# A change to a kernel

A Trainium2 kernel in raw Bass. Each change is traced through the code before it is run; then its result is given, and at the end why.

## The inputs

From the reference program:

~~~python
D_MODEL = 1024
BATCH = 1
SEQ = 512
DEPTH = 1
GRID_W = 64
CTX_LEN = 256
NA_HEADS = 8
NA_HEAD_DIM = 64
NA_WIDTH = NA_HEADS * NA_HEAD_DIM
NA_KH = 8
NA_KW = 16
NA_QB_W = 16
NA_KB_W = NA_QB_W + NA_KW
NA_NCB = GRID_W // NA_QB_W
HG_HEADS = 4
HG_DK = 128
HG_WIDTH = HG_HEADS * HG_DK
HG_CHUNK = 64
MIX_WIDTH = NA_WIDTH + HG_WIDTH
IN_COLS = 3 * NA_WIDTH + 5 * HG_WIDTH
PEER_HEADS = 8
PEER_NKEYS = 128
PEER_EXPERTS = PEER_NKEYS * PEER_NKEYS
PEER_TOPK = 16
PEER_DQ = 256
PEER_BLOCK = 128
N_MOD = 6
EPS = 1e-6
DEPTH_2 = 2
BLOCK = 128
RET_HEADS = 4
RET_DIM = 128
SB_HEADS = 8
SB_DIM = 64
DIFF_HEADS = 8
DIFF_DIM = 64
REL_BUCKETS = 32
REL_MAX_DIST = 128
D_FF = 2816
CONV_W = 3
ALPHA = (2 * DEPTH_2) ** 0.25
BETA = (8 * DEPTH_2) ** -0.25
LN_EPS = 1e-5
ROPE_BASE = 10000.0
RET_W = RET_HEADS * RET_DIM
SB_W = SB_HEADS * SB_DIM
EVEN_IN = 4 * RET_W + 3 * SB_W
EVEN_SPLITS = [RET_W, 2 * RET_W, 3 * RET_W, 4 * RET_W, 4 * RET_W + SB_W, 4 * RET_W + 2 * SB_W]
def setup_inputs(seed=0):
    out = dict(first_inputs(seed))
    for name, value in second_inputs(seed + 1).items():
        if name != "x":
            out[name + "_2"] = value
    return out
def setup_inputs(seed=0):
    import zlib
    import numpy as np
    out = dict(_drawn_inputs(seed))
    spreads = {}
    factors = {'b_mod': 4.555,
     'norm1': 4.495,
     'norm2': 13.128,
     'na_rpb': 8.0,
     'hg_lb': 4.556,
     'hg_norm': 5.717,
     'lam_q1_2': 8.0,
     'lam_k1_2': 8.0,
     'lam_q2_2': 42.44,
     'lam_k2_2': 33.528,
     'subln_g_2': 27.516,
     'conv_b_2': 6.339}
    for name, (base, spread) in spreads.items():
        noise = np.random.default_rng([zlib.crc32(name.encode()), seed]).standard_normal(out[name].shape)
        drawn = base * np.exp(spread * noise) if base else spread * noise
        out[name] = jnp.asarray(drawn.astype(out[name].dtype))
    for name, factor in factors.items():
        out[name] = (out[name] * factor).astype(out[name].dtype)
    return out
~~~

## The kernel

This version passes the check below. Parts that the changes do not touch are left out, as marked.

~~~python
from contextlib import ExitStack
import concourse.bass as bass
import numpy as np
from concourse import mybir
F32 = mybir.dt.float32
F32R = mybir.dt.float32r
U32 = mybir.dt.uint32
U8 = mybir.dt.uint8
ALU = mybir.AluOpType
ACT = mybir.ActivationFunctionType
AX = mybir.AxisListType
P = 128
D = 1024
KT = D // P
S = 512
C = 256
GRID_W, ROWS = 64, 8
NA_HEADS, NA_KH, NA_KW, QB, KB = 8, 8, 16, 16, 32
NCB = GRID_W // QB
KC0 = [min(max(QB * b - NA_KW // 2, 0), GRID_W - KB) for b in range(NCB)]
DR, DC = 2 * NA_KH - 1, 2 * NA_KW - 1
BIAS_W = KB + QB
HG_HEADS, HG_UNIT = 4, 128
PEER_HEADS, NKEYS, TOPK = 8, 128, 16
SLOTS = PEER_HEADS * TOPK
TT = S // P
RET_HEADS, SB_HEADS, DIFF_HEADS = 4, 8, 8
D_FF = 2816
FT = D_FF // P
DEPTH_2 = 2
ALPHA = (2 * DEPTH_2) ** 0.25
LAM_INIT = 0.8 - 0.6 * float(np.exp(-0.3 * 1))
EPS, LN_EPS = 1e-6, 1e-5
MASKED = -1e30
LN_MIN = 2.0 ** -63
LN_EXP, SILU = "natural_log_exp_and_others", "silu_and_others"
BLK = 8
NSLOT = 4
NROW = 8
PARTS = [(0, 16 * a, 16 * b) for a, b in ((0, 1), (1, 2), (2, 4), (4, 8))] + [(j, 0, SLOTS) for j in range(1, TT)]
EXP_AT = [0, 4, 16, 36, 94, 184, 312]
EARLY, EARLY_IN_WQ, EARLY_FROM = 24, 20, 5
COPY_ROWS = 256
COPIES = 2 * NKEYS * NKEYS // COPY_ROWS
POOL_COPIES = NA_HEADS // 2 * NCB + 12
SECTIONS = [("mod1", 16), ("q", 4), ("k", 4), ("v", 4), ("hq", 4), ("zf", 4), ("zb", 4), ("i", 4), ("g", 4),
# ... lines 47 to 50 left out
FIRST, NCHUNK = {}, 0
# ... lines 52 to 65 left out
WHOLE = [(FIRST[_name], dict(SECTIONS)[_name]) for _name in ("mod1", "mod2", "mod3")]
def nth_split(c):
    return c - sum(n for first, n in WHOLE if first < c)
# ... lines 69 to 73 left out
NORM_FROM = {name: KT * j for j, name in enumerate(("h1", "hc", "h2", "x2", "x3", "x4", "x5", "out"))}
PARAMS = [("norm1", KT), ("norm2", KT), ("norm_f", KT), ("b_mod", 48), ("hg_lb", 16), ("hg_norm", HG_HEADS),
# ... lines 76 to 78 left out
PCOL, NPAR = {}, 0
# ... lines 80 to 82 left out
def build(nc, t):
    ctx = ExitStack()
    place = {}
    with ctx:
        def sb(name, shape, dt=F32):
            x = ctx.enter_context(nc.sbuf_tensor(name, shape, dt))
            n = int(np.prod(shape[1:])) * (1 if dt == U8 else 4)
            place[name] = (nc.sbuf_base - n, list(shape))
            return x
        def over(name, dt, shape=None, column=0):
            offset, whole = place[name]
            return nc.alloc_sbuf_tensor_at(f"{name}_{'r' if dt == F32R else 'f'}{column}", shape or whole, dt,
                                           offset=offset + 4 * column)
        def sem(name):
            return ctx.enter_context(nc.semaphore(name))
        RING = sb("RING", [P, NSLOT, BLK * P])
        RHI = sb("RHI", [P, NSLOT, BLK * P], F32R)
        XL, XC = sb("XL", [P, KT, S]), sb("XC", [P, KT, C])
        HL, HC = sb("HL", [P, KT, S]), sb("HC", [P, KT, C])
        AR = sb("AR", [P, 30720])
        PAR = sb("PAR", [P, NPAR])
        IDN, ONES = sb("IDN", [P, P]), sb("ONES", [P, P])
        IDN_R = sb("IDN_R", [P, P], F32R)
        MOD = sb("MOD", [P, 48, 2])
        CS = sb("CS", [P, 2 * KT + 30])
        A1, A2 = sb("A1", [P, KT, 2]), sb("A2", [P, KT])
        STAT = sb("STAT", [P, S])
        SMALL = sb("SMALL", [P, 256])
        RLO, HL_R, HC_R, XC_R = (over(n, F32R) for n in ("RING", "HL", "HC", "XC"))
        RHI_F = over("RHI", F32)
        PS = ctx.enter_context(nc.psum_tensor("PS", [P, 8 * 512], F32))
        PEER_UV = nc.dram_tensor("peer_uv", (NKEYS * NKEYS, 2 * D), F32, kind="Internal").ap()
        def bank(b, a=0, n=512):
            return PS[:, b * 512 + a:b * 512 + a + n]
        def ar(a, n):
            return AR[:, a:a + n]
        def par(name):
            a, n = PCOL[name]
            return PAR[:, a:a + n]
        s_in = sem("inputs_landed")
        w_landed = [sem(f"chunk_landed{j}") for j in range(NSLOT)]
        chunk_used = sem("chunk_used")
        phase = sem("phase_done")
        dve_step, act_step, pool_step = sem("vector_step"), sem("scalar_step"), sem("gpsimd_step")
        w_high, w_split = sem("chunk_high_parts"), sem("chunk_split")
        x_split = sem("activations_split")
        norm_out = sem("norm_out")
        s_out = sem("output_written")
        def barrier(eng, n):
            eng.drain().then_inc(phase, 1)
            eng.wait_ge(phase, 4 * n)
        def passing(eng, n):
            eng.drain().then_inc(phase, 1)
        class Steps:
            def __init__(self, eng, s):
                self.eng, self.s, self.n = eng, s, 0
            def done(self, ins):
                ins.then_inc(self.s, 1)
                self.n += 1
            def wait(self):
                self.eng.wait_ge(self.s, self.n)
        def weights(pe, c):
            pe.wait_ge(w_landed[c % NSLOT], 16 * (c // NSLOT + 1))
        def part(ring, c, a, n):
            return ring[:, c % NSLOT, a:a + n]
        def three_passes(out, stationary, moving, pe, start, stop):
            (sh, sl), (mh, ml) = stationary, moving
            pe.matmul(out, sh, mh, start=start, stop=False)
            pe.matmul(out, sh, ml, start=False, stop=False)
            return pe.matmul(out, sl, mh, start=False, stop=stop)
        QT = ar(0, 2048).rearrange("p (a b) -> p a b", a=4)
        KL = ar(2048, 2048).rearrange("p (a b) -> p a b", a=4)
        KC = ar(4096, 1024).rearrange("p (a b) -> p a b", a=4)
        V = ar(5120, 5120).rearrange("p (a b) -> p a b", a=10)
        HQ = ar(10240, 2048)
        Z = [ar(12288, 3072), ar(15360, 3072)]
        IV = ar(18432, 3072).rearrange("p (a b) -> p a b", a=6)
        G = ar(21504, 2048).rearrange("p (a b) -> p a b", a=4)
        VW = ar(12288, 4096).rearrange("p (a b) -> p a b", a=4)
        VC = ar(16384, 1024).rearrange("p (a b) -> p a b", a=4)
        MIX = ar(23552, 4096).rearrange("p (a b) -> p a b", a=8)
        EW = ar(27648, 3072)
        SQ = ar(0, 6144)
        def parts_at(a, n=KT):
            return over("AR", F32R, [P, n, S], a)
        over_mix = parts_at(23552)
        H1S, HCS, H2S = (over_mix, HL_R), (XC_R, HC_R), (parts_at(8192), parts_at(12288))
        MIXS, X2S, X4S = (parts_at(8192), over_mix), (over_mix, HL_R), (parts_at(16384), parts_at(20480))
        XFS = (parts_at(22528), parts_at(26624))
        FACTS = (parts_at(0, FT), parts_at(FT * S, FT))
        SB_CONST = over("AR", F32R, [P, 3, P])
        SBW = 1280
        SBS = [[over("AR", F32R, [P, SBW], 512 + SBW * (2 * j + x)) for x in range(2)] for j in range(2)]
        STRIPS = [[over(n, F32R, [P, 4, S], a) for n, a in x] for x in ((("XC", 0), ("HC", 0)),
                                                                        (("AR", 12288), ("AR", 14336)))]
        FULL = ar(FT * S, FT * S).rearrange("p (a b) -> p a b", a=FT)
        def rotary(eng, steps, src, dst, tmp):
            x1, x2 = (src.rearrange("p (n x) s -> p x n s", x=2)[:, x] for x in range(2))
            y1, y2 = (dst.rearrange("p (n x) s -> p x n s", x=2)[:, x] for x in range(2))
            cos, sin = (c.unsqueeze(1).to_broadcast([P, 2, S]) for c in (COS, SIN))
            ta, tb = (tmp[:, 1024 * j:1024 * j + 1024].rearrange("p (n s) -> p n s", n=2) for j in range(2))
            for y, c1, c2, op in ((y1, cos, sin, ALU.subtract), (y2, sin, cos, ALU.add)):
                eng.tensor_tensor(ta, x1, c1, ALU.mult)
                steps.done(eng.tensor_tensor(tb, x2, c2, ALU.mult))
                steps.wait()
                steps.done(eng.tensor_tensor(y, ta, tb, op))
                steps.wait()
        def unit(d, j, h):
            n = [4, 5, 0, 1, 2, 3][j] if d == 0 else [5, 4, 3, 2, 1, 0][j]
            return (TT * h + n if n < TT else 4 * TT + 2 * h + n - TT), n
        def slot(d, j):
            return (TT - 1 if d == 0 else 0) if j == 0 else unit(d, j + 1, 0)[1]
        HLF, HCF, XCF = (x[:].rearrange("p k s -> p (k s)") for x in (HL, HC, XC))
        BT = EW.rearrange("p (h k m) -> p h k m", h=NA_HEADS, k=NA_KH)
        HM = HLF[:, 3072:3584].bitcast(U8)
        MROWS = [ar(8192, 512), EW[:, 2048:2560], STAT[:]]
        def row_of(x, n):
            return x[32 * (n % 4):32 * (n % 4) + 32, P * (n % 16 // 4):P * (n % 16 // 4) + P]
        def turned_rows(b):
            return bank(b).rearrange("p (n x) -> p n x", x=32)[:, :, 0:2]
        NP_ = [HLF[:, 512 * j:512 * j + 512] for j in range(4)]
        NPT = [HLF[:, 2048 + 512 * j:2560 + 512 * j] for j in range(2)]
        NBM = [HCF[:, 256 * j:256 * j + 256] for j in range(4)]
        NA_STEPS = NA_HEADS // 2 * NCB
        HALVES = [slice(0, 64), slice(64, P)]
        NEGMAX, ROWSUM, ROWINV = (SMALL[:, 32 * j:32 * j + 32] for j in range(3))
        B = HLF[:, 0:3072]
        QE, AT, QK = [ar(0, 2048), ar(2048, 2048)], [ar(4096, 2048), ar(6144, 2048)], ar(8192, 2048)
        SS = [x.rearrange("p (h n v) -> p h n v", h=HG_HEADS, n=TT) for x in (XCF, HCF)]
        EB = [SMALL[:, 128 + 24 * d:152 + 24 * d] for d in range(2)]
        HG_BLOCKS = (4, 5, 0, 1, 2, 3)
        LB, OML = SMALL[:, 176:184], SMALL[:, 184:192]
        HT = ar(0, 4096).rearrange("p (a b) -> p a b", a=TT)
        KEYS = ar(4096, 2048).rearrange("p (a b) -> p a b", a=16)
        Q2 = ar(6144, 2048).rearrange("p (a b) -> p a b", a=4)
        SCALL = ar(16384, 2048 * TT).rearrange("p (t a b) -> p t a b", t=TT, a=16)
        SC = [SCALL[:, j] for j in range(TT)]
        SC2 = ar(24576, 2048).rearrange("p (a b) -> p a b", a=16)
        V16 = ar(26624, 256).rearrange("p (a b) -> p a b", a=16)
        I16 = ar(26880, 256).bitcast(U32).rearrange("p (a b) -> p a b", a=16)
        I16F = ar(27136, 256)
        TOP = ar(27392, 128).rearrange("p (a b) -> p a b", a=8)
        POS, POSH, POSL = (ar(27520 + 128 * j, 128).bitcast(U32) for j in range(3))
        POSHF, POSLF, SEL1, SEL2, EXPV = (ar(27904 + 128 * j, 128) for j in range(5))
        SUMV = ar(28544, 8)
        IDX = XCF[:, 0:512].bitcast(U32)
        GATE, RAW, GA = XCF[:, 512:1024], XCF[:, 1024:1536], XCF[:, 1536:2048]
        ROWS_UV = [ar(4096 + 2 * D * j, 2 * D) for j in range(6)] + [
            RHI_F[:, 2 * j:2 * j + 2, :].rearrange("p a b -> p (a b)") for j in range(2)]
        SC2_FIRST = HCF[:, 0:1024].rearrange("p (a b) -> p a b", a=8)
        WEIGHT = HCF[:, 1152:1664]
        EARLY_ROWS = [ar(28672, 2 * D), ar(24576, 2 * D), HLF[:, 0:2 * D], HLF[:, 2 * D:4 * D]]
        NEARLY = len(EARLY_ROWS)
        NSCALED = 6
        SCALED = [ar(28672 + D * j, D) for j in range(2)] + [HLF[:, D * j:D * j + D] for j in range(4)]
        four = lambda a: ar(a, 2048).rearrange("p (a b) -> p a b", a=4)
        RQ, RK, RG, SBQ, SBK, RV, SV, RQR, RKR = (four(2048 * j) for j in range(9))
        COS, SIN = ar(18432, 512), ar(18944, 512)
        DECAY = four(19456)
        PAST, NPAST, NTRI, NONE = (ar(21504 + 128 * j, 128) for j in range(4))
        SDEC = NP_
        RO = EW[:, 0:2048].rearrange("p (a b) -> p a b", a=4)
        RSQ = HLF[:, 0:2048].rearrange("p (a b) -> p a b", a=4)
        RST = HLF[:, 2048:4096].rearrange("p (a b) -> p a b", a=4)
        SBL, SBP = [HLF[:, 0:SBW], EW[:, 0:SBW]], [HLF[:, SBW:2 * SBW], EW[:, SBW:2 * SBW]]
        SBA = [HLF[:, 2 * SBW:3 * SBW], ar(14336, SBW), ar(14336 + SBW, SBW)]
        SBQ_TURNED, SBK_TURNED = (x.rearrange("p (a b) -> p a b", a=4) for x in (XCF, HCF))
        RT_BANKS = [(0, 1), (2, 7)]
        eight = lambda a: ar(a, 4096).rearrange("p (a b) -> p a b", a=8)
        DQL, DKL = over("AR", F32R, [P, KT, S], 0), over("AR", F32R, [P, KT, S], 4096)
        DK, STRIP = eight(4096), eight(12288)
        DQH = over("AR", F32R, [P, KT, S], 24576)
        DKH = [over("AR", F32R, [P, S], 28672 + S * h)[:] for h in range(4)] + [
            over("HL", F32R, [P, S], 3072 + S * h)[:] for h in range(2)] + [
            over("AR", F32R, [P, S], 16384 + S * h)[:] for h in (6, 7)]
        DLATE = 6
        MIX3S = parts_at(16384), parts_at(20480)
        DO = eight(20480)
        DV = ar(8192, 4096).rearrange("p (a b) -> p a b", a=TT)
        DP = [[x[:, a + 512 * r:a + 512 * r + 512] for r in range(2)] for x, a in ((HLF, 0), (HLF, 1024), (AR, 16384))]
        DWT = [HLF[:, 2048 + 512 * j:2560 + 512 * j] for j in range(2)]
        DNM, DRS, DRI = SMALL[:, 0:64], SMALL[:, 64:128], SMALL[:, 128:192]
        LAMS, NLAM, SUBG = SMALL[:, 192:198], SMALL[:, 198:199], SMALL[:, 199:200]
        DSS = DROOT = SMALL[:, 200:232]
        DJUNK = [STAT[:, P * j:P * j + P] for j in range(TT)]
        DBY_POOL = 7
        s_bt, s_hm, masks_ready = sem("bias_table_landed"), sem("level_masks_landed"), sem("level_masks_ready")
        s_keys, s_even, s_strip = sem("keys_landed"), sem("even_tables_landed"), sem("strips_landed")
        cs_ready, mod_ready = sem("silu_c_ready"), sem("modulation_ready")
        mod_rows, mod_turned = sem("modulation_rows"), sem("modulation_turned")
        par_in, cs_filled = sem("parameters_landed"), sem("silu_c_filled")
        ctx_sq, ctx_sum, ctx_root, ctx_scaled = sem("ctx_sq"), sem("ctx_sum"), sem("ctx_root"), sem("ctx_scaled")
        n1 = {"use": 0, **{k: sem(f"n1_{k}") for k in ("sq", "sum", "root", "scaled")}}
        rms_sems = {k: sem(f"rms_{k}") for k in ("res", "sq", "sum", "root", "scaled")}
        n2, nf = ({"use": j, **rms_sems} for j in range(2))
        ln_sems = {k: sem(f"ln_{k}") for k in ("res", "sq", "sum", "root", "scaled", "mean", "dev")}
        ln = [{"use": j, **ln_sems} for j in range(4)]
        def after(eng, s, key, n, per):
            eng.wait_ge(s[key], s["use"] * per + n)
        v_turned, eye_ready = sem("v_turned"), sem("eye_ready")
        proj = [sem(f"proj{j}_evacuated") for j in range(3)]
        na = {k: sem(f"na_{k}") for k in ("bias", "s", "max", "exp", "p", "t", "pt", "av", "o", "inv")}
        lb_ready = sem("lower_bound_ready")
        hg_sems = {k: sem(f"hg_{k}") for k in ("f", "lf", "ready", "qe", "at", "d", "e", "qk", "a", "p", "kd", "kt",
                                               "kz", "u")}
        hg = [{"use": d, **hg_sems} for d in range(2)]
        ho = {k: sem(f"ho_{k}") for k in ("o", "sq", "sum", "root")}
        wq_evac, ht_full, ht_evac = sem("wq_evacuated"), sem("ht_full"), sem("ht_evacuated")
        pk_s, pk_sc, pk_top, pk_exp, pk_idx = (sem(f"pk_{k}") for k in ("s", "sc", "top", "exp", "idx"))
        uv_copied, uv_copied_late = sem("peer_uv_copied"), sem("peer_uv_copied_late")
        row_landed = [sem(f"row_landed{j}") for j in range(NROW)]
        early_landed = [sem(f"early_row_landed{j}") for j in range(NEARLY)]
        dotted = sem("rows_dotted")
        gelu, weight_ready, gate_ready = sem("gelu"), sem("weight_ready"), sem("gate_ready")
        row_scaled, scaled_used = sem("row_scaled"), sem("scaled_row_used")
        tile_added = sem("tile_added")
        strip_split = sem("strips_split")
        sb_turned = sem("stick_breaking_halves_turned")
        rt = {k: sem(f"rt_{k}") for k in ("s", "d", "av", "o", "sum", "dev", "sq", "var", "root")}
        sb_const = sem("sb_constants_ready")
        st = {k: sem(f"sb_{k}") for k in ("z", "l", "read", "sp", "w", "a", "o", "ev")}
        up_sems = {k: sem(f"up_{k}") for k in ("c", "half", "evac", "sg", "full", "high", "act", "down")}
        up = [{"use": l, **up_sems} for l in range(2)]
        df = {k: sem(f"df_{k}") for k in ("lam", "lams", "lame", "late", "s", "max", "exp", "w", "t", "wt", "av", "o",
                                          "squares", "root", "scaled", "scaled_last", "turned")}
        dv_evac = sem("dv_evacuated")
        def copy_rows(eng, i, done):
            rows, x = slice(COPY_ROWS * (i // 2), COPY_ROWS * (i // 2 + 1)), i % 2
            eng.dma_start(PEER_UV[rows, D * x:D * x + D], t[("peer_u", "peer_v")[x]][rows]).then_inc(done, 16)
        def row(n):
            return EARLY_ROWS[n % NEARLY] if n < EARLY else ROWS_UV[n % NROW]
        def row_signal(n):
            if n < EARLY:
                return early_landed[n % NEARLY], 16 * (n // NEARLY + 1)
            return row_landed[n % NROW], 16 * ((n - EARLY) // NROW + 1)
        def scaled_row(n):
            return row(n)[:, D:2 * D] if n < EARLY else SCALED[n % NSCALED]
        def sum_bank(tt, k):
            return bank(4 - 2 * (tt % 2) + k // 4, P * (k % 4), P)
        nc_block = ctx.enter_context(nc.Block())
        @nc_block.sync
        def _(sp):
            sp.dma_start(PAR[:], t["par"]).then_inc(par_in, 16)
            sp.dma_start(XL[:], t["xl"]).then_inc(s_in, 16)
            sp.dma_start(XC[:], t["xc"]).then_inc(s_in, 16)
            sp.dma_start(IDN[:], t["ident"]).then_inc(s_in, 16)
            sp.dma_start(ONES[:], t["ones"]).then_inc(s_in, 16)
            for c in range(FIRST["rq"]):
                if c >= NSLOT:
                    sp.wait_ge(chunk_used, c - NSLOT + 1)
                sp.dma_start(RING[:, c % NSLOT, :], t["wstream"][c]).then_inc(w_landed[c % NSLOT], 16)
                for i in COPIES_AFTER.get(c, ()):
                    copy_rows(sp, i, uv_copied)
            with sp.Fori(FIRST["rq"] // NSLOT, NCHUNK // NSLOT) as g:
                for j in range(NSLOT):
                    sp.wait_ge(chunk_used, g * NSLOT + (j - NSLOT + 1))
                    sp.dma_start(RING[:, j, :], t["wstream"][g * NSLOT + j]).then_inc(w_landed[j], 16)
            sp.wait_ge(phase, 4 * 17)
            sp.dma_start(t["out"], XL[:]).then_inc(s_out, 16)
            sp.wait_ge(s_out, 16)
        @nc_block.gpsimd
        def _(pool):
            steps = Steps(pool, pool_step)
            late = iter(range(COPIES - POOL_COPIES, COPIES))
            barrier(pool, 1)
            pool.dma_start(BT, t["na_bias"]).then_inc(s_bt, 16)
            barrier(pool, 2)
            pool.dma_start(XCF, t["level_masks"]).then_inc(s_hm, 16)
            pool.wait_ge(s_bt, 16)
            for i in range(2 * NA_STEPS):
                pair, b = divmod(i // 2, NCB)
                h = 2 * pair + i % 2
                off = QB * b - KC0[b]
                if i >= 4:
                    pool.wait_ge(na["s"], i - 3)
                if i % 2 == 0:
                    copy_rows(pool, next(late), uv_copied_late)
                if i % 8 == 3:
                    copy_rows(pool, next(late), uv_copied_late)
                pool.tensor_tensor(NBM[i % 4].rearrange("p (k j) -> p k j", k=NA_KH), BT[:, h, :, QB - off:QB - off + KB],
                                   par("na_mask")[:, KB * b:KB * b + KB].unsqueeze(1).to_broadcast([P, NA_KH, KB]),
                                   ALU.add).then_inc(na["bias"], 1)
            pool.wait_ge(s_hm, 16)
            pool.tensor_copy(HM, XCF).then_inc(masks_ready, 1)
            pool.memset(MROWS[2], 0.0).then_inc(phase, 1)
            pool.wait_ge(phase, 4 * 3)
            for d in range(2):
                s = hg[d]
                pool.memset(AT[d], 0.0).then_inc(s["at"], 1)
                after(pool, s, "ready", 1, 1)
                for y in range(14):
                    m, half = 1 << (y // 2), y % 2
                    if y >= 2:
                        after(pool, s, "qk", y - 1, 14)
                    bv = B[:, 1024 * half:1024 * half + 1024].rearrange("p (n m) -> p n m", m=2 * m)
                    ev = EW[:, 1024 * half:1024 * half + 1024].rearrange("p (n m) -> p n m", m=2 * m)
                    lo, hi = slice(0, m), slice(m, 2 * m)
                    n = 512 // m
                    qs, ks, ref = (hi, lo, bv[:, :, m - 1:m]) if d == 0 else (lo, hi, bv[:, :, m:m + 1])
                    ref = ref.to_broadcast([P, n, m])
                    pool.tensor_tensor(ev[:, :, qs], bv[:, :, qs], ref, ALU.subtract)
                    pool.tensor_tensor(ev[:, :, ks], ref, bv[:, :, ks], ALU.subtract).then_inc(s["d"], 1)
                bu, last = B.rearrange("p (u s) -> p u s", u=24), (P - 1 if d == 0 else 0)
                eu = EW.rearrange("p (u s) -> p u s", u=24)
                for n, b in enumerate(HG_BLOCKS):
                    if n in (2, 4):
                        after(pool, s, "qk", 13 if n == 2 else 14, 14)
                    u = slice(4 * b, 4 * b + 4)
                    pool.tensor_tensor(eu[:, u], bu[:, u, last:last + 1].to_broadcast([P, 4, P]), bu[:, u],
                                       ALU.subtract).then_inc(s["d"], 1)
                barrier(pool, 4 + d)
            for _ in range(4):
                copy_rows(pool, next(late), uv_copied_late)
            barrier(pool, 6)
            pool.dma_start(KEYS, t["keys"]).then_inc(s_keys, 16)
            passing(pool, 7)
            pool.wait_ge(chunk_used, FIRST["out"] + KT)
            for i in late:
                copy_rows(pool, i, uv_copied_late)
            pool.wait_ge(uv_copied, 16 * (COPIES - POOL_COPIES))
            pool.wait_ge(uv_copied_late, 16 * POOL_COPIES)
            for i, (tt, lo, hi) in enumerate(PARTS):
                pool.wait_ge(pk_idx, i + 1)
                for j in range(lo, hi):
                    n = SLOTS * tt + j
                    if n == 2:
                        pool.wait_ge(ht_full, 2 * TT)
                    if n == EARLY:
                        pool.wait_ge(chunk_used, FIRST["wq"] + 16)
                        pool.wait_ge(pk_s, 16)
                    if NEARLY <= n < EARLY:
                        pool.wait_ge(scaled_used, n - NEARLY + 1)
                    if n >= EARLY + NROW:
                        pool.wait_ge(row_scaled, n - NROW + 1)
                    pool.indirect_dma_start(row(n), None, PEER_UV,
                                            bass.IndirectOffsetOnAxis(ap=IDX[:, n:n + 1], axis=0)
                                            ).then_inc(row_signal(n)[0], 16)
            barrier(pool, 8)
            for dst, name in ((COS, "cos"), (SIN, "sin"), (ar(19456, 2048), "decay"), (ar(21504, 512), "sb_masks")):
                pool.dma_start(dst, t[name]).then_inc(s_even, 16)
            barrier(pool, 9)
            pool.wait_ge(proj[1], 8)
            pool.wait_ge(s_even, 64)
            rotary(pool, steps, RK, RKR, HCF)
            barrier(pool, 10)
            for src, turned in ((SBQ, SBQ_TURNED), (SBK, SBK_TURNED)):
                for r, to in zip(HALVES, HALVES[::-1]):
                    pool.dma_start(turned[to], src[r]).then_inc(sb_turned, 16)
            for n in range(11, 15):
                barrier(pool, n)
            pool.dma_start(STRIP, t["strips"]).then_inc(s_strip, 16)
            barrier(pool, 15)
            for h in range(DBY_POOL):
                pool.wait_ge(df["root"], h + 1)
                for ib in range(TT):
                    o = DO[:, h, P * ib:P * ib + P]
                    ins = pool.tensor_scalar(o, o, DROOT[:, TT * h + ib:TT * h + ib + 1], None, ALU.mult)
                ins.then_inc(df["scaled"], 1)
            for n in range(16, 18):
                barrier(pool, n)
        @nc_block.tensor
        def _(pe):
            def split(name, k):
                pe.wait_ge(x_split, SPLIT_FROM[name] + k + 1)
            def parts(c, k):
                return part(RHI, c, P * k, P), part(RLO, c, P * k, P)
            def tile(xs, k, cols=slice(None)):
                return [x[:, k, cols] for x in xs]
            def tiles(c, n, xs, name, to, free, base=0, xs2=None, to2=None, follow=None, lead=None, lag=2):
                together = 3 if base == 0 else 0
                if together:
                    pe.wait_ge(w_split, nth_split(c + together - 1) + 1)
                for k in range(KT if together else 0):
                    if lead is not None:
                        lead(k)
                    split(name, k)
                    for i in range(together):
                        mm = three_passes(to(i), parts(c + i, k), tile(xs, k), pe, k == 0, k == KT - 1)
                        if k == KT - 1:
                            mm.then_inc(chunk_used, 1)
                if together and follow is not None:
                    for i in range(together - lag):
                        follow(i)
                for i in range(together, n):
                    pe.wait_ge(w_split, nth_split(c + i) + 1)
                    b = base + i
                    if b >= 3:
                        if isinstance(free, dict):
                            after(pe, free, "res", b - 2, KT)
                        else:
                            pe.wait_ge(free, b - 2)
                    for k in range(KT):
                        mm = three_passes(to(b), parts(c + i, k), tile(xs, k), pe, k == 0, k == KT - 1)
                    if xs2 is not None:
                        for k in range(KT):
                            mm = three_passes(to2(b), parts(c + i, k), tile(xs2, k), pe, k == 0, k == KT - 1)
                    mm.then_inc(chunk_used, 1)
                    if follow is not None and i >= 2:
                        follow(i - lag)
                if follow is not None:
                    for i in range(n - lag, n):
                        follow(i)
                return base + n
            def token_tiles(c, stationary, first, free, base):
                if free is not None:
                    pe.wait_ge(free, base)
                for j in range(4):
                    pe.wait_ge(w_split, nth_split(c + j) + 1)
                    for i, (xs, cols) in enumerate(stationary):
                        for x in range(2):
                            k = 2 * j + x
                            w = [part(ring, c + j, 512 * x, 512) for ring in (RHI, RLO)]
                            mm = three_passes(bank(first + i), tile(xs, k, cols), w, pe, k == 0, k == KT - 1)
                    mm.then_inc(chunk_used, 1)
                return base + len(stationary)
            def token_columns(n):
                return slice(P * n, P * n + P)
            def total(b, src, ready, n=S, piece=None):
                for k in range(KT):
                    if piece is not None:
                        pe.wait_ge(ready, piece * (k + 1))
                    mm = pe.matmul(bank(b, 0, n), ONES[:], src[:, k, :], start=(k == 0), stop=(k == KT - 1))
                return mm
            squares = ar(0, 4096).rearrange("p (k s) -> p k s", k=KT)
            def add_up(b, x, k, s, ready, total):
                after(pe, s, ready, k + 1, KT)
                mm = pe.matmul(bank(b), ONES[:], x[:, k, :], start=(k == 0), stop=(k == KT - 1))
                if k == KT - 1:
                    mm.then_inc(s[total], 1)
            def rms(s):
                return lambda k: add_up(6, squares, k, s, "sq", "sum")
            def mean(s):
                return lambda k: add_up(6, XL, k, s, "res", "mean")
            def variance(s):
                for k in range(KT):
                    add_up(7, squares, k, s, "sq", "sum")
            def modulation(c, which, b):
                for i in which:
                    weights(pe, c + i)
                for k in range(KT):
                    for i in which:
                        mm = pe.matmul(row_of(bank(b), i), CS[:, 2 * k:2 * k + 32], part(RING, c + i, P * k, P),
                                       start=(k == 0), stop=(k == KT - 1), skip_group_check=True)
                mm.then_inc(chunk_used, len(which))
            def turn_rows(n, b):
                pe.wait_ge(mod_rows, n + 1)
                for j in range(4):
                    mm = pe.transpose(bank(b, P * j, P), MROWS[n][:, P * j:P * j + P], IDN[:])
                mm.then_inc(mod_turned, 1)
            main, side = (lambda i: bank(i % 3)), (lambda i: bank(3 + i % 3, 0, C))
            eyes = IDN_R[:].unsqueeze(1).to_broadcast([P, 4, P])
            def keep_clock(b, n):
                for _ in range(n):
                    pe.matmul(bank(b), IDN_R[:], eyes, start=True, stop=True)
            pe.wait_ge(cs_filled, 1)
            pe.wait_ge(cs_ready, 1)
            for i in range(0, 16, 2):
                modulation(FIRST["mod1"], (i, i + 1), 7)
                if i == 2:
                    pe.wait_ge(s_in, 64)
                    pe.wait_ge(n1["sq"], 1)
                    total(0, SQ[:, 0:4096].rearrange("p (k s) -> p k s", k=KT), None).then_inc(n1["sum"], 1)
                if i == 4:
                    pe.wait_ge(ctx_sq, 1)
                    total(1, SQ[:, 4096:6144].rearrange("p (k s) -> p k s", k=KT), None, C).then_inc(ctx_sum, 1)
            turn_rows(0, 6)
            passing(pe, 1)
            pe.wait_ge(eye_ready, 1)
            keep_clock(5, 16)
            free = proj[0]
            b = tiles(FIRST["q"], 4, H1S, "h1", main, free)
            for k in range(KT):
                split("hc", k)
            for name in ("k", "v"):
                b = tiles(FIRST[name], 4, H1S, "h1", main, free, b, HCS, side)
            b = tiles(FIRST["hq"], 4, H1S, "h1", main, free, b)
            pe.wait_ge(free, b - 4)
            for i in range(10):
                pe.wait_ge(free, b - 2)
                src, n = (VW, i) if i < 8 else (VC, i - 8)
                for a in range(4):
                    mm = pe.transpose(bank(b % 3, P * a, P), src[:, a, token_columns(n)], IDN[:])
                mm.then_inc(v_turned, 1)
                b += 1
            for name in ("zf", "zb"):
                b = tiles(FIRST[name], 4, H1S, "h1", main, free, b, HCS, side)
            b = token_tiles(FIRST["i"], [(H1S, token_columns(n)) for n in range(4)]
                            + [(HCS, token_columns(n)) for n in range(2)], 0, free, b)
            pe.wait_ge(free, b)
            tiles(FIRST["g"], 4, H1S, "h1", main, free, b)
            keep_clock(7, 8)
            barrier(pe, 2)
            def na_scores(t):
                pair, b = divmod(t, NCB)
                pe.wait_ge(na["bias"], 2 * t + 2)
                if t >= 2:
                    pe.wait_ge(na["exp"], 2 * t - 2)
                for x, r in enumerate(HALVES):
                    pe.matmul(bank(2 * (t % 2) + x, 256, 256), QT[r, pair, P * b:P * b + P], KC[r, pair, :],
                              start=True, stop=True)
                for x, r in enumerate(HALVES):
                    win = KL[r, pair, :].rearrange("p (r w) -> p r w", r=ROWS)[:, :, KC0[b]:KC0[b] + KB]
                    pe.matmul(bank(2 * (t % 2) + x, 0, 256), QT[r, pair, P * b:P * b + P], win, start=True, stop=False)
                for x in range(2):
                    pe.matmul(bank(2 * (t % 2) + x, 0, 256), IDN[:], NBM[(2 * t + x) % 4], start=False,
                              stop=True).then_inc(na["s"], 1)
            def na_turn(t):
                for x in range(2):
                    pe.wait_ge(na["p"], 2 * t + x + 1)
                    if t >= 1:
                        pe.wait_ge(na["pt"], 2 * t + x - 1)
                    for j in range(4):
                        mm = pe.transpose(bank(4 + x, P * j, P), NP_[(2 * t + x) % 4][:, P * j:P * j + P], IDN[:])
                    mm.then_inc(na["t"], 1)
            def na_values(t):
                pair, b = divmod(t, NCB)
                pe.wait_ge(na["pt"], 2 * t + 2)
                if t >= 2:
                    pe.wait_ge(na["o"], t - 1)
                for j, w in enumerate((2 * b, 2 * b + 1, 8, 9)):
                    for x, r in enumerate(HALVES):
                        mm = pe.matmul(bank(6 + t % 2, 0, P)[r, :], V[:, w, 64 * (2 * pair + x):64 * (2 * pair + x) + 64],
                                       NPT[x][:, P * j:P * j + P], start=(j == 0), stop=(j == 3), skip_group_check=True)
                mm.then_inc(na["av"], 1)
            na_scores(0)
            keep_clock(7, 6)
            for t in range(NA_STEPS + 2):
                if t + 1 < NA_STEPS:
                    na_scores(t + 1)
                if t >= 2:
                    na_values(t - 2)
                if 1 <= t <= NA_STEPS:
                    na_turn(t - 1)
            barrier(pe, 3)
            made = iter(range(32))
            def modulate(n):
                for _ in range(n):
                    i = next(made)
                    modulation(FIRST["mod2"], [i], 6 + i // 16)
# ... lines 622 to 677 left out
            def turn_tokens(i):
                tt, half = divmod(i, 2)
                if i >= 3:
                    pe.wait_ge(ht_evac, i - 2)
                for j in range(4):
                    mm = pe.transpose(bank(3 + i % 3, P * j, P), HL[:, 4 * half + j, P * tt:P * tt + P], IDN[:])
                mm.then_inc(ht_full, 1)
# ... lines 685 to 699 left out
            def add_slot(n):
                tt, j = divmod(n, SLOTS)
                if n == 0:
                    pe.wait_ge(ht_evac, 2 * TT)
                pe.wait_ge(row_scaled, n + 1)
                for k in range(KT):
                    mm = pe.matmul(sum_bank(tt, k), scaled_row(n)[:, P * k:P * k + P], IDN[:],
                                   start=(j == 0 and k % 4 == 0), stop=(j == SLOTS - 1), is_transpose=True,
                                   skip_group_check=True)
                mm.then_inc(scaled_used, 1)
# ... lines 710 to 727 left out
            def rt_scores(t):
                pair, j = divmod(t, TT)
                if t >= 2:
                    pe.wait_ge(rt["d"], 2 * t - 2)
                for x in range(2):
                    a = 2 * pair + x
                    for y, r in enumerate(HALVES):
                        mm = pe.matmul(bank(RT_BANKS[t % 2][y], 0, S - P * j), RKR[r, a, P * j:P * j + P],
                                       RQR[r, a, P * j:S], start=(x == 0), stop=(x == 1))
                        if x == 1:
                            mm.then_inc(rt["s"], 1)
            def rt_values(t):
                pair, j = divmod(t, TT)
                for y in range(2):
                    h = 2 * pair + y
                    pe.wait_ge(rt["d"], 2 * t + y + 1)
                    if j == 0 and pair == 1:
                        pe.wait_ge(rt["o"], y + 1)
                    pe.matmul(bank(3 + y, P * j, S - P * j), RV[:, j, P * h:P * h + P],
                              SDEC[(2 * t + y) % 4][:, 0:S - P * j], start=(j == 0), stop=(j == TT - 1),
                              skip_group_check=True).then_inc(rt["av"], 1)
# ... lines 749 to 769 left out
                def score(j, k, q, r, bb, at, cols, start):
                    return pe.matmul(bank(bb, at, cols.stop - cols.start), k[r, a, P * j:P * j + P], q[r, a, cols],
                                     start=start, stop=True, skip_group_check=True)
                def diagonal(j):
                    score(j, SBK_TURNED, SBQ_TURNED, other, b, P * j, slice(P * j, P * j + P), j == 0)
# ... lines 775 to 786 left out
                def add(bb, at, n, lhs, a):
                    for x in SBS[h % 2]:
                        mm = pe.matmul(bank(b + bb, at, n), lhs, x[:, a:a + n], start=False, stop=True,
                                       skip_group_check=True)
                    return mm
# ... lines 792 to 865 left out
            def weights_up(pe, u, c0, g, j):
                pe.wait_ge(w_split, g * BLK + (nth_split(c0 + j) + 1))
                pe.wait_ge(u["evac"], g * BLK + (2 * FT * u["use"] + j + 1))
                for k in range(KT):
                    mm = three_passes(bank(j % 4), parts(c0 + j, k), tile(XFS, k), pe, k == 0, k == KT - 1)
                mm.then_inc(chunk_used, 1)
# ... lines 872 to 904 left out
            def df_turn(i):
                pe.wait_ge(df["w"], i + 1)
                if i >= 2:
                    pe.wait_ge(df["wt"], i - 1)
                for j in range(i % TT + 1):
                    mm = pe.transpose(bank(4 + i % 2, P * j, P), DP[i % 3][0][:, P * j:P * j + P], IDN[:])
                mm.then_inc(df["t"], 1)
# ... lines 912 to 954 left out
        def _(act):
            steps = Steps(act, act_step)
            def chunk(c):
                act.wait_ge(chunk_used, c + 1)
            def root(out, src, scale, eps):
                steps.done(act.activation(out, src, ACT.Ln, scale=scale, bias=par(eps)))
                steps.wait()
                return act.activation(out, out, ACT.Exp, scale=-0.5)
            def rms(s, gain, shift, to):
                act.preload_act_table_set(LN_EXP)
                for k in range(KT):
                    after(act, s, "res", k + 1, KT)
                    act.activation(ar(S * k, S), XL[:, k, :], ACT.Square).then_inc(s["sq"], 1)
                after(act, s, "sum", 1, 1)
                root(STAT[:], bank(6), 1.0 / D, "eps").then_inc(s["root"], 1)
                scale(s, gain, shift, to)
            def scale(s, gain, shift, to):
                for k in range(KT):
                    after(act, s, "scaled", k + 1, KT)
                    act.activation(to[:, k, :], HL[:, k, :], ACT.Identity, scale=gain(k), bias=shift(k)).then_inc(norm_out, 1)
            def layer_norm(s, g, b):
                act.preload_act_table_set(LN_EXP)
                for k in range(KT):
                    after(act, s, "dev", k + 1, KT)
                    act.activation(ar(S * k, S), HL[:, k, :], ACT.Square).then_inc(s["sq"], 1)
                after(act, s, "sum", 1, 1)
                root(STAT[:], bank(7), 1.0 / D, "ln_eps").then_inc(s["root"], 1)
                scale(s, lambda k: g[:, k:k + 1], lambda k: b[:, k:k + 1], XL)
            def evacuate_rows(n, c, b):
                chunk(c + 15)
                act.activation(MROWS[n], bank(b), ACT.Copy).then_inc(mod_rows, 1)
# ... lines 986 to 1005 left out
            def done(ins):
                ins.then_inc(free, 1)
# ... lines 1008 to 1104 left out
            def top_exp(i):
                lo, hi = PARTS[i][1:]
                act.wait_ge(pk_top, i + 1)
                act.activation(EXPV[:, lo:hi], EXPV[:, lo:hi], ACT.Exp).then_inc(pk_exp, 1)
            def scores_out(q):
                for i in range(2 * q, 2 * q + 2) if q < TT else ():
                    tt, half = divmod(i, 2)
                    act.wait_ge(ht_full, i + 1)
                    act.activation(HT[:, tt, 512 * half:512 * half + 512], bank(3 + i % 3), ACT.Copy).then_inc(ht_evac, 1)
                act.wait_ge(pk_s, q + 1)
                act.activation(SCALL[:, :, q, :], bank(6 + q % 2).rearrange("p (t b) -> p t b", t=TT),
                               ACT.Copy).then_inc(pk_sc, 1)
            def scale_pair(n):
                if n in EXP_AT[1:]:
                    top_exp(EXP_AT.index(n))
                for i, (tt, lo, hi) in enumerate(PARTS):
                    if n == SLOTS * tt + lo:
                        act.wait_ge(gate_ready, i + 1)
                act.wait_ge(dotted, n + 2)
                act.activation(GA[:, n:n + 2], RAW[:, n:n + 2], ACT.Gelu).then_inc(gelu, 1)
                act.wait_ge(gelu, n // 2 + 1)
# ... lines 1126 to 1128 left out
                for x in range(2):
                    act.wait_ge(weight_ready, n + x + 1)
                    if EARLY <= n < EARLY + NSCALED:
                        act.wait_ge(scaled_used, EARLY if x or n > EARLY else EARLY - 1)
                    elif n >= EARLY:
                        act.wait_ge(scaled_used, n + x - NSCALED + 1)
                    act.activation(scaled_row(n + x), row(n + x)[:, D:2 * D], ACT.Copy,
# ... lines 1136 to 1180 left out
            def sb_exp(h):
                act.wait_ge(st["w"], h + 1)
                if h >= 3:
                    act.wait_ge(st["o"], (h - 1) // 2)
                act.activation(SBA[h % 3][:, 0:512], bank(3 * (h % 2)), ACT.Exp)
                act.activation(tail(SBA[h % 3]), wide(3 * (h % 2) + 1), ACT.Exp).then_inc(st["a"], 1)
# ... lines 1187 to 1201 left out
            def ln_params(name, l):
                a = PCOL[name][0] + KT * l
                return PAR[:, a:a + KT]
# ... lines 1205 to 1207 left out
                def pair(g, j):
                    for x in (2 * j, 2 * j + 1):
                        act.wait_ge(chunk_used, g * BLK + (c0 + x + 1))
                        if x == 2 * j:
                            act.wait_ge(u["act"], g * 4 + (FT * l + j + 1))
                        act.activation(HL[:, x, :], bank(x % 4), ACT.Identity,
                                       scale=PAR[:, bass.ds(g * BLK + (cw + 2 * 2 * FT + x), 1)],
                                       bias=PAR[:, bass.ds(g * BLK + (cb + x), 1)]).then_inc(u["c"], 1)
                    act.wait_ge(u["evac"], g * BLK + (2 * FT * l + 4 + x + 1))
                    act.activation(HL[:, x, :], HL[:, x, :], ACT.Silu).then_inc(u["sg"], 1)
# ... lines 1218 to 1238 left out
            def head_root(h):
                act.wait_ge(df["squares"], TT * (h + 1))
                root(DROOT[:, TT * h:TT * h + TT], DSS[:, TT * h:TT * h + TT], 1.0 / P, "ln_eps").then_inc(df["root"], 1)
# ... lines 1242 to 1272 left out
        def _(dve):
            steps = Steps(dve, dve_step)
            def split_chunk(c, g=0, per=0):
                hi, lo, x = (r[:, c % NSLOT, :] for r in (RHI, RLO, RING))
                n = nth_split(c)
                dve.wait_ge(w_landed[c % NSLOT], g * (16 * per // NSLOT) + 16 * (c // NSLOT + 1))
                dve.tensor_copy(hi, x).then_inc(w_high, 1)
                dve.wait_ge(w_high, g * per + (n + 1))
                dve.tensor_tensor(lo, x, hi.bitcast(F32), ALU.subtract).then_inc(w_split, 1)
            ahead = NSLOT - 1
            def first_chunks(name):
                for c in range(ahead):
                    split_chunk(FIRST[name] + c)
            def chunks(name, done=0):
                for c in range(done, dict(SECTIONS)[name]):
                    split_chunk(FIRST[name] + c)
            def split_tile(x, hi, lo, to, n=1):
                steps.done(dve.tensor_copy(hi, x))
                steps.wait()
                dve.tensor_tensor(lo, x, hi.bitcast(F32), ALU.subtract).then_inc(to, n)
            def split_norm(name, k, x, parts):
                dve.wait_ge(norm_out, NORM_FROM[name] + k + 1)
                split_tile(x[:, k, :], parts[0][:, k, :], parts[1][:, k, :], x_split)
            def split_mix(*which):
                for k in which or range(KT):
                    split_tile(MIX[:, k, :], MIXS[0][:, k, :], MIXS[1][:, k, :], x_split)
            def finish(s, src, name, x, parts):
                after(dve, s, "root", 1, 1)
                for k in range(KT + 2):
                    if k < KT:
                        dve.tensor_tensor(HL[:, k, :], src[:, k, :], STAT[:], ALU.mult).then_inc(s["scaled"], 1)
                    if k >= 2 and name is not None:
                        split_norm(name, k - 2, x, parts)
            def normed(s, name, x, parts):
                finish(s, XL, name, x, parts)
            def layer_norm(s, early, name, x, parts):
                after(dve, s, "mean", 1, 1)
                for k in range(KT):
                    dve.scalar_tensor_tensor(HL[:, k, :], bank(6), -1.0 / D, XL[:, k, :], ALU.mult,
                                             ALU.add).then_inc(s["dev"], 1)
                early()
                finish(s, HL, name, x, parts)
# ... lines 1315 to 1324 left out
            def add_bias(n, b):
                a = 16 * n
                dve.wait_ge(mod_turned, n + 1)
                return dve.tensor_tensor(MOD[:, a:a + 16, :], turned_rows(b),
                                         par("b_mod")[:, a:a + 16].unsqueeze(2).to_broadcast([P, 16, 2]), ALU.add)
# ... lines 1330 to 1392 left out
                def take(x):
                    lv, a = x // 2, 1024 * (x % 2)
                    after(dve, s, "a", x + 1, 16)
                    mask = HM[:, (8 * d + lv) * P:(8 * d + lv + 1) * P].unsqueeze(1).to_broadcast([P, 8, P])
                    dve.copy_predicated(AT[d][:, a:a + 1024].rearrange("p (u t) -> p u t", u=8), mask,
                                        PS[:, a:a + 1024].rearrange("p (u t) -> p u t", u=8)).then_inc(s["p"], 1)
# ... lines 1399 to 1454 left out
            def dots(k):
                for n in range(dots_made[0], dots_made[0] + k):
                    dve.wait_ge(*row_signal(n))
                    u = row(n)[:, 0:D]
                    dve.scalar_tensor_tensor(u, u, 1.0, HT[:, n // SLOTS, :], ALU.mult, ALU.mult,
                                             accum_out=RAW[:, n:n + 1]).then_inc(dotted, 1)
                dots_made[0] += k
            def dots_to(n):
                dots(max(n - dots_made[0], 0))
# ... lines 1464 to 1557 left out
            def nothing(k):
                pass
            def up_to(n):
                return lambda k: dots(max(min(k, n - dots_made[0]), 0))
# ... lines 1562 to 1579 left out
            def add_tile(tt, done):
                dve.wait_ge(scaled_used, SLOTS * (tt + 1))
                for k in range(KT):
                    x = XL[:, k, P * tt:P * tt + P]
                    ins = dve.scalar_tensor_tensor(x, sum_bank(tt, k), MOD[:, 40 + k, 0:1], x,
                                                   ALU.mult, ALU.add)
                    done(k, ins)
            def whole_tile(k, ins):
                if k == KT - 1:
                    ins.then_inc(tile_added, 1)
            for tt in range(TT):
                if tt + 1 < TT:
                    if tt == 0:
                        dve.wait_ge(scaled_used, EARLY)
                    first_keys(tt + 1, range(16), dots)
                    if tt >= 1:
# ... lines 1596 to 1635 left out
            def sb_out(p):
                dve.wait_ge(st["o"], p + 1)
                dve.tensor_copy(MIX[:, 4 + p, :], bank(6 + p % 2)).then_inc(st["ev"], 1)
# ... lines 1639 to 1655 left out
            def residual(s, c, n_chunks, split, tile_end, ready, *norm):
                for k in range(KT):
                    while split < min(tile_end(k) + ahead + 1, n_chunks):
                        split_chunk(c + split)
                        split += 1
                    ready(k)
                    dve.scalar_tensor_tensor(XL[:, k, :], XL[:, k, :], ALPHA, bank(k % 3), ALU.mult, ALU.add
                                             ).then_inc(s["res"], 1)
                layer_norm(s, *norm)
            def mix_out(name, s, *norm):
                c = FIRST[name]
                residual(s, c, KT, ahead, lambda k: k, lambda k: dve.wait_ge(chunk_used, c + k + 1), *norm)
# ... lines 1668 to 1692 left out
                def ready(k):
                    last = FT * k + FT - 1
                    if last % BLK == BLK - 1:
                        dve.wait_ge(chunk_used, FIRST[f"down{l}"] + last // BLK + 1)
                    else:
                        tiles = [(FT * n + FT - 1) % BLK != BLK - 1 for n in range(KT)]
                        after(dve, u, "down", sum(tiles[:k + 1]), sum(tiles))
# ... lines 1700 to 1777 left out
def feature_chunks(w):
    return w.reshape(KT, P, -1, P).transpose(2, 1, 0, 3).reshape(-1, P, BLK * P)
def token_chunks(w):
    return w.reshape(4, 2, P, 512).transpose(0, 2, 1, 3).reshape(4, P, BLK * P)
def down_chunks(w):
    blocks = w.reshape(FT, P, KT, P).transpose(2, 0, 1, 3).reshape(FT, BLK, P, P)
    return blocks.transpose(0, 2, 1, 3).reshape(FT, P, BLK * P)
def columns(v):
    return np.moveaxis(v.reshape(-1, P), 1, 0)
def constants():
# ... lines 1788 to 1809 left out
    t["cos"], t["sin"] = (np.tile(g(ang).astype(f), (2, 1)) for g in (np.cos, np.sin))
# ... lines 1811 to 1823 left out
def layout(a):
# ... lines 1825 to 1850 left out
    params = {"norm1": columns(a["norm1"]), "norm2": columns(a["norm2"]), "norm_f": columns(a["norm_f"]),
# ... lines 1852 to 1858 left out
              "iota": np.tile(np.arange(TOPK, dtype=np.float32), (P, 1)), "na_mask": k["na_mask"]}
# ... lines 1860 to 1871 left out
def kernel(**inputs):
    import concourse.bacc as bacc
    from concourse.bass_utils import run_bass_kernel_spmd
    nc = bacc.Bacc("TRN2", target_bir_lowering=False, num_devices=1)
    arrays, t = {}, {}
    for name, a in layout({k: np.asarray(v) for k, v in inputs.items()}).items():
        arrays[f"in_{name}"] = np.ascontiguousarray(a)
        t[name] = nc.dram_tensor(f"in_{name}", a.shape, mybir.dt.from_np(a.dtype), kind="ExternalInput").ap()
    t["out"] = nc.dram_tensor("out_x", (P, KT, S), F32, kind="ExternalOutput").ap()
    build(nc, t)
    r = run_bass_kernel_spmd(nc, [arrays], core_ids=[0])
    return r.results[0]["out_x"].transpose(2, 1, 0).reshape(1, S, D)
~~~

## The check

Each version is built for the chip and then run in the instruction-level simulator with its race detector on. The run must end, and the outputs must be finite and agree with the reference within bounds. A version can fail by a data race, a semaphore race, a deadlock, NaN or inf, wrong values, a read of memory that it has not written, or a refusal by the build. The simulator fills memory that was never written with NaN and refuses most reads of bytes that still belong to an earlier tile.

## Change 1, to the kernel above

~~~diff
--- before.py
+++ after.py
@@ -291,7 +291,6 @@
         pk_s, pk_sc, pk_top, pk_exp, pk_idx = (sem(f"pk_{k}") for k in ("s", "sc", "top", "exp", "idx"))
         uv_copied, uv_copied_late = sem("peer_uv_copied"), sem("peer_uv_copied_late")
         row_landed = [sem(f"row_landed{j}") for j in range(NROW)]
-        early_landed = [sem(f"early_row_landed{j}") for j in range(NEARLY)]
         dotted = sem("rows_dotted")
         gelu, weight_ready, gate_ready = sem("gelu"), sem("weight_ready"), sem("gate_ready")
         row_scaled, scaled_used = sem("row_scaled"), sem("scaled_row_used")
@@ -312,9 +311,7 @@
         def row(n):
             return EARLY_ROWS[n % NEARLY] if n < EARLY else ROWS_UV[n % NROW]
         def row_signal(n):
-            if n < EARLY:
-                return early_landed[n % NEARLY], 16 * (n // NEARLY + 1)
-            return row_landed[n % NROW], 16 * ((n - EARLY) // NROW + 1)
+            return row_landed[n % NROW], 16 * (n // NROW + 1)
         def scaled_row(n):
             return row(n)[:, D:2 * D] if n < EARLY else SCALED[n % NSCALED]
         def sum_bank(tt, k):
~~~

### Trace

1. The hunks.
 - Hunk 1 deletes the four semaphores `early_landed`.
 - Hunk 2 makes `row_signal(n)` return `row_landed[n % NROW], 16 * (n // NROW + 1)` for every n. Gathers 0..23 therefore signal on the eight semaphores that formerly served only n >= 24. No buffer moves: `row(n)` still gives `EARLY_ROWS[n % 4]` for n < 24 and `ROWS_UV[n % 8]` after.

2. Is a name left dangling? The printed users are `pool.indirect_dma_start(...).then_inc(row_signal(n)[0], 16)` and `dve.wait_ge(*row_signal(n))` in `dots`. Neither quotes `early_landed`. No printed line misses the deleted name.

3. Do the totals agree? Semaphore 0 takes n = 0, 8, 16, 24, 32, with waits of 16, 32, 48, 64, 80. Semaphore 4 takes 4, 12, 20, 28, with waits of 16, 32, 48, 64. Since EARLY = 24 is three times NROW, n = 24 expects 64, which is three earlier increments of 16 plus its own. The last, n = 511, is on semaphore 7 and expects 16 * 64 = 1024, the 64th gather there. Every wait can be reached, so no deadlock comes from the arithmetic.

4. Can two gathers on one semaphore be in flight together? The Trainium skill's DMA page says that engines finish independently, and that two DMAs in flight on one semaphore can let the earlier wait pass on the later one's increments; it asks for one semaphore per in-flight slot. So each gather n + 8 must be issued after the wait for gather n has been met.

5. The early range, n + 8 < 24. The guard is `if NEARLY <= n < EARLY: pool.wait_ge(scaled_used, n - NEARLY + 1)`. Gather 8 waits for 5, so slots 0..4 have been added. `add_slot` waits for `row_scaled`, ACT waits for `dotted`, and the dot waited for the landing. Gather 0 is consumed before gather 8 starts. Gather 23 waits for 20, covering slots 0..19, while its partner is 15. This range is ordered.

6. The late range, n >= 32. `pool.wait_ge(row_scaled, n - NROW + 1)` gives 25 at n = 32, so slot 24 was scaled, hence dotted and landed. Gather 511 waits for 504, covering slot 503. Ordered too.

7. The crossover, n = 24..31. Here neither `NEARLY <= n < EARLY` nor `n >= EARLY + NROW` holds. The last slot guard passed by Pool is 20, at n = 23. Gathers 24..27 share semaphores 0..3 with 16..19, which that guard covers. Gathers 28..31 share semaphores 4..7 with 20..23, which it does not cover.

8. Does another wait close it? At n == 24 Pool waits for `chunk_used` at `FIRST["wq"] + 16` and `pk_s` at 16. These protect RHI, the KEYS/Q2 area and H2S, where ROWS_UV lies. `pk_idx` is waited for at n = 16 (value 2) and next at n = 32, so nothing new comes between. Whether `pk_s` 16 follows the dots of 20..23 depends on `key_scores` and `first_keys`, partly left out, and on where the left-out PE lines call `add_slot`. The constant `EARLY_IN_WQ` = 20 suggests that only twenty early slots are handled within the wq stretch, leaving 20..23 for afterwards. The later `dve.wait_ge(scaled_used, EARLY)` points the same way, but does not prove it.

9. Following the crossover on semaphore 4: rows 4 and 12 leave it at 32. Gather 20 should raise it to 48, and the dot of slot 20 waits for 48. If Pool has passed `pk_s` 16, it issues 24..28 without waiting for slot 20. Gather 28 adds up to 16 on the same counter, so a mixture of both gathers' increments can reach 48. Common issue on Pool does not help, because the skill's DMA page gives no ordering of completion across the 16 engines. In the earlier kernel, 20 used `early_landed[0]` and 28 used `row_landed[4]`, so this overlap was harmless.

10. Other forms of failure: row addresses and data guards are unchanged, so a new memory conflict could arise only through the mixed count. No operand or size changes for the build to refuse.

11. Weighing: totals agree, and all pairs except 20/28, 21/29, 22/30 and 23/31 are ordered by printed lines. Those four have no printed guard, and the unseen key-score order would have to supply one. The forecast is a semaphore race at the handover from early to late rows, with the left-out lines as the remaining doubt.

Verdict before the run: it fails with a semaphore race (chance of passing: 24 in 100).

### Result

The version failed with a semaphore race.

~~~text
SemaphoreRace: Pool (I-769) increments semaphore 195:row_landed4 from 48 to 64 and is not ordered after DVE (I-21748)'s wait for it >= 48, which can be met by Pool (I-740) (incremented it to 48) and also by this update: on hardware the wait may pass after either.
~~~

## Trying a fix

Step 9 found this fault: semaphore 195, row_landed4, is raised from 48 to 64 by gather 28 (I-769), gather 20 is I-740, and the wait for 48 (I-21748) is slot 20's. Pool needs an order after that dot; `dotted` supplies it, and equally for 21/29, 22/30 and 23/31.

~~~diff
--- before.py
+++ after.py
@@ -410,4 +410,6 @@
                     if NEARLY <= n < EARLY:
                         pool.wait_ge(scaled_used, n - NEARLY + 1)
+                    if EARLY <= n < EARLY + NROW:
+                        pool.wait_ge(dotted, n - NROW + 1)
                     if n >= EARLY + NROW:
                         pool.wait_ge(row_scaled, n - NROW + 1)
~~~

Gather 28 now waits for `dotted` at 21, which only the dot after the wait for 48 can bring; 29 to 31 follow alike. Slots are dotted in order, so slot 20's dot cannot need gather 28, whereas `row_scaled` might depend on later dots in left-out lines. The remaining risks are an unseen Vector wait on a later Pool step, or another race behind this first report. Both look small. Chance of passing: 92 in 100.

The patched version passed the check.

The run confirms that an order after slot 20's wait removes the race and adds no deadlock; the patched version was not run on a chip. The patch cures the fault and keeps the four semaphores merged away. It gives up issuing gathers 28..31 ahead of the dots of slots 20..23; at 24..27 the wait adds nothing to `scaled_used` at 20. The printed `act.wait_ge(dotted, n + 2)` shows that scaling slot 20 also waits for slot 21's dot; that `row_scaled` might depend on still later dots was a guess at left-out lines, not tested.

## Why change 1 failed

An increment that a `>=` wait does not count, but by which that wait can also be met, must be ordered after that wait, or after the increments that it counted. The message reports that gather 28's increment is not ordered after slot 20's wait, which it can help to meet, and the Trainium skill's DMA page gives the reason: engines finish independently. Before the change, `early_landed` kept early and late rows on separate counters. On a chip, the dot could read a row still partly unlanded (not run).

The trace in hindsight. The forecast was right, and its cause is the reported one. Steps 7 and 9 decided it. Step 4 is stricter than the rule: gather n + 8 may also be ordered after all of gather n's increments, without waiting for the dot's own wait; at 20/28 neither order was there. Step 8 rested on left-out lines (`key_scores`, `first_keys`) and on a guess from `EARLY_IN_WQ`; the result settles that doubt, since the wait for `pk_s` 16 did not order slot 20's wait before gather 28. Steps 3, 5 and 6 recount correctly. Step 7's pairs 21/29, 22/30 and 23/31 are likely the same fault, but the message names only one semaphore, and the patched version orders all four pairs at once.

To carry over. When DMAs that had separate completion semaphores are merged onto one, check at the handover between their guard ranges that each reuse is ordered after the earlier wait on that semaphore, or after the full increments which that wait counts.
